# A change to a kernel

A Trainium2 kernel in raw Bass. Each change is traced through the code before it is run; then its result is given, and at the end why.

## The inputs

From the reference program:

~~~python
D_MODEL = 1024
BATCH = 1
SEQ = 1024
DEPTH = 1
CHUNK = 64
WINDOW = 128
WIN_CHUNKS = WINDOW // CHUNK
HEAD_DIM = 64
N_Q_HEADS = 8
N_KV_HEADS = 2
GQA_GROUP = N_Q_HEADS // N_KV_HEADS
ATTN_WIDTH = N_Q_HEADS * HEAD_DIM
KV_WIDTH = N_KV_HEADS * HEAD_DIM
ROPE_THETA = 10000.0
SSM_WIDTH = D_MODEL // 2
SSM_GROUP = 16
SSM_GROUPS = SSM_WIDTH // SSM_GROUP
SSM_STATE = 64
DT_MIN = 0.001
DT_MAX = 0.1
MEM_LEN = 256
X_HEADS = 4
X_HEAD_DIM = 128
X_WIDTH = X_HEADS * X_HEAD_DIM
N_BRANCH = 3
D_FF = 4 * D_MODEL
EPS = 1e-6
NEG_INF = -1e30
_IN_SIZES = [ATTN_WIDTH, KV_WIDTH, KV_WIDTH, SSM_WIDTH, X_WIDTH, N_BRANCH * D_MODEL]
_IN_SPLITS = [int(v) for v in np.cumsum(_IN_SIZES)[:-1]]
IN_COLS = int(sum(_IN_SIZES))
kernel_name = 'chunk_causal_hybrid_swa_s5_memxattn_block'
~~~

The reference program's inputs, by name, type and shape:

~~~text
x: float32 [1, 1024, 1024]
mem: float32 [1, 256, 1024]
positions: int32 [1, 1024]
g_mix_pre: float32 [1, 1024]
g_mix_post: float32 [1, 1024]
g_mem: float32 [1, 1024]
g_mlp_pre: float32 [1, 1024]
g_mlp_post: float32 [1, 1024]
sinks: float32 [1, 8]
w_in: float32 [1, 1024, 4864]
w_mem_kv: float32 [1, 1024, 1024]
ssm_A_re: float32 [1, 32, 64]
ssm_A_im: float32 [1, 32, 64]
ssm_log_dt: float32 [1, 32]
ssm_B_re: float32 [1, 32, 64, 16]
ssm_B_im: float32 [1, 32, 64, 16]
ssm_C_re: float32 [1, 32, 16, 64]
ssm_C_im: float32 [1, 32, 16, 64]
ssm_D: float32 [1, 512]
w_glu: float32 [1, 512, 1024]
w_branch_attn: float32 [1, 512, 1024]
w_branch_ssm: float32 [1, 512, 1024]
w_branch_mem: float32 [1, 512, 1024]
w_out: float32 [1, 1024, 1024]
w_up: float32 [1, 1024, 4096]
w_down: float32 [1, 4096, 1024]
~~~

## The kernel

This version passes the check below. Parts that the changes do not touch are left out, as marked.

~~~python
from contextlib import ExitStack, contextmanager
import numpy as np
import concourse.bass as bass
from concourse import mybir
P = 128
D = 1024
L = 1024
KT = D // P
NT = L // P
MEM = 256
HD = 64
CH = 64
NCH = L // CH
W512 = 512
BT = W512 // P
XH = 4
DFF = 4096
EPS = 1e-6
STEP = 8
NC8 = L // STEP
NPAIR = 16
SG = 16
ST = 64
RP = 4
C_V, C_U, C_QX, C_G = 640, 768, 1280, 1792
# ... lines 26 to 32 stand in the diff
          ("glu", 16), ("mergeM", 16), ("mergeS", 16), ("out", 28), ("upA", 4), ("mlp", 192)]
OUT_ORDER = ["w0", "w1", "w2", "h0", "w3", "h1", "w4", "h2", "w5", "h3", "w6", "h4", "w7", "h5", "h6", "h7"]
FIRST = {}
_n = 0
for _name, _count in STAGES:
    FIRST[_name] = _n
# ... lines 39 to 45 left out
        c = float(np.floor(value / 2.0 ** (e - bits + 1)) * 2.0 ** (e - bits + 1))
        out.append(c)
        value -= c
    return out + [float(np.float32(value))]
# ... lines 50 to 55 stand in the diff
def pv_event(g, part):
    if part < 2:
        return part if g == 0 else 2 + 3 * (g - 1) + part
    return 4 + 3 * g if g < 7 else 23
# ... lines 60 to 70 left out
def hybrid_layer(nc, a, out):
    f32, f32r, i32 = mybir.dt.float32, mybir.dt.float32r, mybir.dt.int32
    ALU, ACT, AX = mybir.AluOpType, mybir.ActivationFunctionType, mybir.AxisListType
    add, sub, mul = ALU.add, ALU.subtract, ALU.mult
    ctx = ExitStack()
    with ctx:
        def sb(name, shape, dt=f32, stack=ctx):
            return stack.enter_context(nc.sbuf_tensor(name, shape, dt))
        def sem(name):
            return ctx.enter_context(nc.semaphore(name))
# ... lines 81 to 94 left out
        ldt = sb("ldt", [NPAIR, 2])
        rho = sb("rho", [P, NPAIR])
        sb("pad", [P, 40])
        raw = sb("raw", [P, 2, UNIT])
        whi = sb("whi", [P, 2, UNIT], f32r)
        wlo = sb("wlo", [P, 2, UNIT], f32r)
        hThi = sb("hThi", [P, KT, L], f32r)
        hTlo = sb("hTlo", [P, KT, L], f32r)
        tok = sb("tok", [P, 4096])
        yst = sb("yst", [P, 4, 512])
        yst2 = yst[:, 0:2, :]
        second = yst[:, 2:4, :].rearrange("p a b -> p (a b)")
        cut = lambda lo, n: second[:, lo:lo + n]
        spar = cut(0, 48).rearrange("p (a k) -> p a k", a=3)
# ... lines 109 to 112 left out
        scr = sb("scr", [P, 2, 512])
        with ExitStack() as att:
            kmT = sb("kmT", [P, XH, MEM], f32, att)
            vm = sb("vm", [P, 2, W512], f32, att)
# ... lines 117 to 125 stand in the diff
                junk = ov("junk", [P, D])
            with overlay() as ov:
                prob = ov("prob", [P, 16, 512])
                pT = ov("pT", [P, 2, 2, 512])
# ... lines 130 to 132 left out
                with overlay() as ov2:
                    vwin = ov2("vwin", [P, NCH, P])
        with overlay() as ov:
            sB = ov("sB", [P, 2, NPAIR, SG])
# ... lines 137 to 143 left out
            wT = ov("wT", [P, 2, RP, P])
            uT = ov("uT", [P, 2 * RP, P])
            E = ov("E", [P, 2, RP, NC8])
            v5 = ov("v5", [P, 2, RP, NC8])
            z5 = ov("z5", [P, 2, RP, NC8])
            xs = ov("xs", [P, 2, RP, NC8])
            t1 = ov("t1", [P, 512])
            t2 = ov("t2", [P, 512])
            t3 = ov("t3", [P, 512])
            t4 = ov("t4", [P, 512])
        with overlay() as ov:
# ... lines 155 to 161 stand in the diff
        gl = [t[:, :, :, :].rearrange("p a b c -> p (a b) c") for t in (E, v5, z5, xs)]
        craw = z5[:, :, :, :].rearrange("p a r (d x) -> p a r d x", d=2)
        sload = scr[0:NPAIR, 0, 0:384].rearrange("p (a x) -> p a x", a=3)
        y_dram = nc.dram_tensor("y_scratch", (2, BT, P, L), f32, kind="Internal").ap()
        g_dram = nc.dram_tensor("gate_scratch", (3, KT, P, L), f32, kind="Internal").ap()
        x1_dram = nc.dram_tensor("x1_scratch", (L, D), f32, kind="Internal").ap()
        banks = [ctx.enter_context(nc.psum_tensor(f"bank{b}", [P, 512], f32)) for b in range(8)]
        bank_full = [sem(f"bank_full{b}") for b in range(8)]
        bank_free = [sem(f"bank_free{b}") for b in range(8)]
        w_loaded = [sem(f"w_loaded{s}") for s in range(2)]
        w_hi, w_lo = sem("w_hi"), sem("w_lo")
        consts = sem("consts")
        gains_in, gain2_in = sem("gains_in"), sem("gain2_in")
# ... lines 175 to 181 stand in the diff
        trig_arg, trig_done = sem("trig_arg"), sem("trig_done")
        x_exp, x_prob = sem("x_exp"), sem("x_prob")
        s_exp, s_prob, sink_arg, sink_exp = sem("s_exp"), sem("s_prob"), sem("sink_arg"), sem("sink_exp")
        turned, rope_done = sem("turned"), sem("rope_done")
        y_sent = [sem(f"y_sent{s}") for s in range(2)]
        g_sent = [sem(f"g_sent{s}") for s in range(2)]
        gate_in = [sem(f"gate_in{s}") for s in range(4)]
        y_loaded = [sem(f"y_loaded{s}") for s in range(4)]
        y_hi, y_lo = sem("y_hi"), sem("y_lo")
        s5_in, s5_small_in = sem("s5_in"), sem("s5_small_in")
        s5_near, s5_dt = sem("s5_near"), sem("s5_dt")
        s5_trig, s5_trig_done = sem("s5_trig"), sem("s5_trig_done")
        s5_x, s5_ca, s5_xs, s5_du, gelu_done = sem("s5_x"), sem("s5_ca"), sem("s5_xs"), sem("s5_du"), sem("gelu_done")
        acc_zero = sem("acc_zero")
        merged = sem("merged")
        m_hi, m_lo = sem("m_hi"), sem("m_lo")
        post_gains = sem("post_gains")
        x_back, x1_made, x1_sent, h2_made = [sem("x_back0"), sem("x_back1")], sem("x1_made"), sem("x1_sent"), sem("h2_made")
        sq_o, sq_x = sem("sq_o"), sem("sq_x")
        f_sq, f_hi, f_lo = sem("f_sq"), sem("f_hi"), sem("f_lo")
        sq_f = sem("sq_f")
        last_gain = sem("last_gain")
        x1_back = [sem(f"x1_back{s}") for s in range(3)]
        out_made, out_sent = sem("out_made"), [sem(f"out_sent{s}") for s in range(3)]
        chain = sem("chain")
        block = ctx.enter_context(nc.Block())
        def wait_free(eng, n, it=0, per=0):
            if n >= 8:
                eng.wait_ge(bank_free[n % 8], n // 8 + it * (per // 8))
        def wait_full(eng, n, it=0, per=0):
            eng.wait_ge(bank_full[n % 8], n // 8 + 1 + it * (per // 8))
        def wait_taken(eng, n, it=0, per=0):
            eng.wait_ge(bank_free[n % 8], n // 8 + 1 + it * (per // 8))
        def parts(u):
            if u in (U_OUT + 2, U_OUT + 3):
                h = slice(2 * (u - U_OUT - 2), 2 * (u - U_OUT - 2) + 2)
                return [y[:, h, :].rearrange("p a b -> p (a b)") for y in (yhi, ylo)]
            return [w[:, u % 2, :] for w in (whi, wlo)]
        def prep_hi(act, u, n_before, it=0, per=0, ev=0):
            dmas = 2 * (u // 2 + 1) + (2 if u >= U_Q else 0)
            act.wait_ge(w_loaded[u % 2], 16 * dmas + it * (16 * per))
            if n_before is not None:
                wait_full(act, n_before, it, ev)
# ... lines 225 to 231 stand in the diff
            return (whi[:, u % 2, :].rearrange("p (k c) -> p k c", c=w), wlo[:, u % 2, :].rearrange("p (k c) -> p k c", c=w))
# ... lines 233 to 240 stand in the diff
                v = raw[:, u % 2, :].rearrange("p (k c) -> p k c", k=kt)
                s = src.rearrange("(k p) c -> p k c", p=P)
                h = kt // 2
                return [(v[:, 0:h, :], s[:, 0:h, :]), (v[:, h:kt, :], s[:, h:kt, :])]
# ... lines 245 to 253 stand in the diff
                u = U_Q + s
                v = raw[:, u % 2, :].rearrange("p (k i j c) -> p k i j c", k=KT, i=2, j=2)
                src = w_in[:, 0:512].rearrange("(k p) (j i c) -> p k i j c", p=P, j=2, c=HD)
                load(u, [(v[:, :, i, j, :], src[:, :, 2 * s + i, j, :]) for i in range(2) for j in range(2)])
            load(U_KV, cols(U_KV, w_in[:, 512:768]))
            gate = lambda i: load(U_GATE[i], cols(U_GATE[i], w_in[:, C_G + 256 * i:C_G + 256 * (i + 1)]))
            gate(0)
            for s in range(2):
                load(U_U + s, cols(U_U + s, w_in[512 * s:512 * s + 512, C_U:C_U + W512], BT))
# ... lines 263 to 269 left out
            for s in range(2):
                u = U_GLU + s
                v = raw[:, u % 2, :].rearrange("p (k h c) -> p k h c", k=BT, h=2)
                src = a["w_glu"][0].rearrange("(k p) (h c) -> p k h c", p=P, h=2)
# ... lines 274 to 285 left out
            for t in range(NT):
                sp.wait_ge(out_made, t + 1)
                if t < NT - 1:
                    sp.dma_start(out[0, t * P:(t + 1) * P, :], tok[:, (1 + t % 3) * D:(2 + t % 3) * D]).then_inc(out_sent[t % 3], 16)
            c = (1 + (NT - 1) % 3) * D
            sp.dma_start(out[0, (NT - 1) * P:, 0:512], tok[:, c:c + 512]).then_inc(out_sent[1], 16)
            sp.wait_ge(out_made, NT + 1)
            sp.dma_start(out[0, (NT - 1) * P:, 512:D], tok[:, c + 512:c + D]).then_inc(out_sent[1], 16)
            for s, count in enumerate((3, 4, 2)):
                sp.wait_ge(out_sent[s], 16 * count)
        @block.gpsimd
        def _(pool):
            g = nc.gpsimd
            g.memset(ident[:, :], 0.0).then_inc(consts, 1)
            g.memset(halfpi[:, :], float(np.float32(np.pi / 2))).then_inc(consts, 1)
            pool.wait_ge(consts, 2)
# ... lines 302 to 318 stand in the diff
            sk = a["sinks"][0].rearrange("(c h) -> h c", h=2)
            for h in range(2):
                g.dma_start(sinkb[64 * h:64 * h + 64, :], sk[h].partition_broadcast(64), allow_slow_non_contiguous=True).then_inc(sinks_in, 16)
            def gates_out(i):
# ... lines 323 to 326 left out
            for q in range(8):
                wait_taken(pool, FIRST["xpv"] + pv_event(q, 2))
# ... lines 329 to 340 left out
            g.dma_start(Dbc[:, :], a["ssm_D"][0].partition_broadcast(P)).then_inc(s5_in, 16)
            gates_out(2)
            pool.wait_ge(s5_in, 112)
            for r in range(4):
                for e in range(2):
                    wait_taken(pool, FIRST[f"s5a{r}"] + e)
                sl = uc[:, 8 * r:8 * r + 8, :, :]
                dd = Dbc[:, P * r:P * r + P].rearrange("p (g c) -> p g c", c=SG).unsqueeze(2).to_broadcast([P, 8, STEP, SG])
                g.tensor_tensor(sl, sl, dd, mul).then_inc(s5_du, 1)
                pool.wait_ge(s5_x, r + 1)
                for kind, odd, power in ((0, 0, 1), (0, 1, 0), (1, 0, 0)):
                    for ri in range(2):
                        dst = near[:, kind, ri, :, :].rearrange("p a (m j c) -> p a m j c", j=2, c=SG)[:, :, :, odd, :]
                        src = Xp[:, ri, :, (7 - power) * SG:(8 - power) * SG].unsqueeze(2).to_broadcast([P, RP, 4, SG])
                        g.tensor_copy(dst, src).then_inc(s5_near, 1)
                gates_out(3 + 2 * r)
                gates_out(4 + 2 * r)
            def y_piece(pc):
                if pc >= 4:
                    pool.wait_ge(y_lo, pc - 3)
                b, half, k = pc // 8, pc % 8 // 4, pc % 4
                g.dma_start(yst[:, k, :], y_dram[b, k, :, half * 512:half * 512 + 512]).then_inc(y_loaded[k], 16)
            def gate_back(i):
# ... lines 364 to 366 left out
                g.dma_start(tok[:, (i % 4) * L:(i % 4 + 1) * L], g_dram[b, i % 8]).then_inc(gate_in[i % 4], 16)
# ... lines 368 to 399 left out
            g.dma_start(tok[:, 0:D], a["g_mix_post"][0].partition_broadcast(P)).then_inc(post_gains, 16)
            pool.wait_ge(merged, 44)
            g.dma_start(tok[:, D:2 * D], a["g_mlp_pre"][0].partition_broadcast(P)).then_inc(post_gains, 16)
# ... lines 403 to 410 left out
            g.dma_start(tok[:, 0:D], a["g_mlp_post"][0].partition_broadcast(P)).then_inc(last_gain, 16)
# ... lines 412 to 415 left out
            def x1_load(t):
                g.dma_start(tok[:, (1 + t % 3) * D:(2 + t % 3) * D], x1_dram[t * P:(t + 1) * P, :]).then_inc(x1_back[t % 3], 16)
# ... lines 418 to 423 left out
        def _(act):
            A = nc.scalar
            def copy_out(n, dst, src=None):
                wait_full(act, n)
                A.activation(dst, banks[n % 8][:, :] if src is None else src, ACT.Copy).then_inc(bank_free[n % 8], 1)
            def square(idx):
# ... lines 430 to 483 stand in the diff
                    for m in range(4):
                        rows = slice(32 * m, 32 * m + 32)
                        ins = A.activation(sinT[rows, :], sinT[rows, :], ACT.Sin, scale=1.0 if m % 2 else -1.0)
                    ins.then_inc(trig_done, 1)
            act.wait_ge(s5_trig, 1)
            A.activation(small[:, 5, :], small[:, 5, :], ACT.Sin, scale=-1.0, bias=halfpi[:, 0:1]).then_inc(s5_trig_done, 1)
            A.activation(small[:, 4, :], small[:, 4, :], ACT.Sin).then_inc(s5_trig_done, 1)
            for e in range(16):
                wait_taken(act, FIRST["xsc"] + e)
                A.activation(prob[:, e, :], prob[:, e, :], ACT.Exp).then_inc(x_exp, 1)
            def turn(i):
                e = ROPE[i]
                src = qwin[:, e // 4, (e // 2) % 2, 8 * (e % 2):8 * (e % 2) + 8, :] if e < 8 else \
                    kT[:, 512 * (e % 2):512 * (e % 2) + 512].rearrange("p (n c) -> p n c", c=CH)
                dst = scr[:, i % 2, :].rearrange("p (n c) -> p n c", c=CH)
# ... lines 499 to 505 left out
            for s in range(2):
                n0 = FIRST["q"] + 4 * s
# ... lines 508 to 514 left out
            n0 = FIRST["kv"]
# ... lines 516 to 527 left out
            def gates(i, between=None):
                n0 = FIRST[f"g{i}"]
# ... lines 530 to 532 left out
                for gp in range(4 * i, 4 * i + 4):
# ... lines 534 to 537 left out
                    A.activation(scr[:, gp % 2, :], banks[n % 8][:, :], ACT.Sigmoid).then_inc(bank_free[n % 8], 1)
# ... lines 539 to 541 left out
            for e in range(16):
                act.wait_ge(sink_arg, e + 1)
                pe4 = prob[:, e, :].rearrange("p (s k) -> p s k", s=4)
                if e < 2:
                    A.activation(pe4[:, 0:2, 0:64], pe4[:, 0:2, 0:64], ACT.Exp)
                    A.activation(pe4[:, 2:4, :], pe4[:, 2:4, :], ACT.Exp).then_inc(s_exp, 1)
                else:
                    A.activation(prob[:, e, :], prob[:, e, :], ACT.Exp).then_inc(s_exp, 1)
            A.activation(sinkx[:, :, :], sinkx[:, :, :], ACT.Exp).then_inc(sink_exp, 1)
            n0 = FIRST["u"]
# ... lines 552 to 562 left out
            for ri in range(2):
                n = FIRST["spc"] + ri
                wait_full(act, n)
                src = banks[n % 8][:, :].rearrange("p (k g o) -> p g k o", g=2, o=SG)
                A.activation(cpk[0:64, ri, :, :], src[0:64, 0, :, :], ACT.Copy)
                A.activation(cpk[64:P, ri, :, :], src[64:P, 1, :, :], ACT.Copy).then_inc(bank_free[n % 8], 1)
            for r in range(4):
                n0 = FIRST[f"s5a{r}"]
# ... lines 571 to 575 left out
                for e in range(2):
                    n = FIRST[f"s5m{r}"] + e
                    wait_full(act, n)
                    for m in range(4):
                        rows = slice(32 * m, 32 * m + 32)
                        src = banks[n % 8][rows, :].rearrange("p (b x) -> p b x", b=4)[:, :, 0:P - 32 * m]
                        dst = Mt[rows, :, :].rearrange("p (q g) x -> p g q x", g=2)[:, e, :, 32 * m:P]
# ... lines 583 to 585 left out
            def y_piece(pc, hi):
                half, k = pc % 8 // 4, pc % 4
# ... lines 588 to 598 left out
            for e in range(8):
                n = FIRST["yg"] + e
                dst = hThi[:, e // 2, :].rearrange("p (c i) -> p i c", i=STEP)[:, 4 * (e % 2):4 * (e % 2) + 4, :]
# ... lines 602 to 609 left out
            for s in range(2):
                n0 = FIRST["glu"] + 8 * s
# ... lines 612 to 665 left out
            def mlp(it, first, last):
                if not first:
                    prep_hi(act, U_MLP + 1, FIRST["mlp"] - 1, it, 4, 24)
                for pc, (s, c, h) in enumerate(UP_FIRST if first else UP_LATER):
# ... lines 670 to 678 left out
                    A.activation(scr[:, pc % 2, :], banks[n % 8][:, :], ACT.Relu).then_inc(bank_free[n % 8], 1)
                    act.wait_ge(f_sq, it * 8 + pc + 1)
                    A.activation(yhi[:, 2 * s + c, h * 512:h * 512 + 512], yst[:, pc % 4, :], ACT.Copy).then_inc(f_hi, 1)
# ... lines 682 to 700 left out
        def _(dve):
# ... lines 702 to 719 left out
            def reduce_angle(x, k):
                do(V.tensor_scalar(k, x, float(np.float32(1 / (2 * np.pi))), MAGIC, mul, add))
                do(V.tensor_scalar(k, k, MAGIC, None, sub))
# ... lines 723 to 726 left out
            def cmul(o, x, y, t):
                mark(V.tensor_tensor(t[0], x[0], y[0], mul))
                mark(V.tensor_tensor(t[1], x[1], y[1], mul))
                mark(V.tensor_tensor(t[2], x[0], y[1], mul))
                mark(V.tensor_tensor(t[3], x[1], y[0], mul))
                settle()
# ... lines 733 to 740 stand in the diff
                dve.wait_ge(square_sum, 2 * pair + 2)
                mark(V.tensor_scalar(v, sumsq[:, c], 1.0 / D, EPS, mul, add))
                mark(V.tensor_scalar(nv, sumsq[:, c], -0.5 / D, -0.5 * EPS, mul, add))
                settle()
                do(V.tensor_scalar(y.bitcast(i32), v.bitcast(i32), -0.5, RSQRT_SEED, mul, add))
                for _ in range(3):
                    do(V.tensor_tensor(t, y, y, mul))
                    do(V.tensor_tensor(t, t, nv, mul))
                    do(V.scalar_tensor_tensor(out=y, in0=t, scalar=1.5, in1=y, op0=add, op1=mul))
            def norm_h(idx):
                if idx >= 2:
                    for e in range(2):
                        wait_full(dve, norm_event(idx - 2, e))
                if idx in (0, 2):
                    dve.wait_ge(gain2_in if idx else gains_in, 16)
                V.scalar_tensor_tensor(out=hst[:, idx % 2, :], in0=xtile(idx), scalar=rs[:, idx:idx + 1],
                                       in1=(gmem if idx < 2 else gpre)[:, :], op0=mul, op1=mul).then_inc(h_made, 1)
# ... lines 758 to 788 stand in the diff
            reduce_angle(sinT[:, :], cosT[:, :])
            dve.sem_inc(trig_arg, 1)
            sm = [small[:, k, :] for k in range(12)]
            def exp_exact(o, x, t):
# ... lines 793 to 795 left out
                do(V.tensor_scalar(k, k, MAGIC, None, sub))
# ... lines 797 to 807 left out
            wait_taken(dve, FIRST["spar"])
# ... lines 809 to 817 left out
            for e in range(16):
# ... lines 819 to 824 left out
                V.scalar_tensor_tensor(out=prob[:, e, :].rearrange("p (h m) -> p h m", h=2), in0=ps, scalar=XS,
                                       in1=m2.unsqueeze(2).to_broadcast([P, 2, MEM]), op0=mul, op1=sub).then_inc(bank_free[n % 8], 1)
            def x_normalise(e):
# ... lines 828 to 832 left out
                V.tensor_tensor(pe2, pe2, d2.unsqueeze(2).to_broadcast([P, 2, MEM]), mul).then_inc(x_prob, 1)
# ... lines 834 to 839 left out
            def rope(i):
                e = ROPE[i]
                half = slice((e % 2) * 512, (e % 2) * 512 + 512)
# ... lines 843 to 971 left out
            for r in range(4):
# ... lines 973 to 998 left out
                for e in range(2):
# ... lines 1000 to 1009 left out
                    dve.sem_inc(bank_free[n % 8], 1)
# ... lines 1011 to 1025 left out
                for e in range(2):
                    n = FIRST[f"s5y{r}"] + e
                    dst = uc[:, 8 * r:8 * r + 8, :, :].rearrange("p (q g) i o -> p g q (i o)", g=2)[:, e]
                    wait_full(dve, n)
                    V.tensor_tensor(dst, banks[n % 8][:, :].rearrange("p (q x) -> p q x", q=4), dst, add).then_inc(bank_free[n % 8], 1)
            prep_lo(dve, U_GATE[11] + 1)
            def y_piece(pc, hi, lo):
                half, k = pc % 8 // 4, pc % 4
                h = slice(half * 512, half * 512 + 512)
                dve.wait_ge(y_hi, pc + 1)
                V.tensor_tensor(lo[:, k, h], yst[:, k, :], hi[:, k, h].bitcast(f32), sub).then_inc(y_lo, 1)
            for pc in range(8):
                y_piece(pc, yhi, ylo)
# ... lines 1039 to 1045 stand in the diff
                for j in range(8):
                    n, d, h = FIRST["mergeA"] + 8 * s + j, 4 * s + j // 2, slice((j % 2) * 512, (j % 2) * 512 + 512)
                    if j % 2 == 0:
                        dve.wait_ge(gate_in[d % 4], 16 * (s + 1))
                    wait_full(dve, n)
                    V.tensor_tensor(acc[:, d, h], banks[n % 8][:, :], tok[:, (d % 4) * L + h.start:(d % 4) * L + h.stop], mul)\
                        .then_inc(merged, 1)
                    dve.wait_ge(merged, 8 * s + j + 1)
                    dve.sem_inc(bank_free[n % 8], 1)
                    if s:
                        y_piece(8 + j, hThi[:, 4:8, :], hTlo[:, 4:8, :])
            for s in range(2):
                prep_lo(dve, U_GLU + s + 1)
                for j in range(4):
# ... lines 1060 to 1063 left out
                    V.tensor_tensor(yst[:, j, :], banks[n % 8][:, :], scr[:, j % 2, :], mul).then_inc(bank_free[n % 8], 1)
                    dve.wait_ge(y_hi, 16 + 4 * s + j + 1)
                    V.tensor_tensor(ylo[:, 2 * s + j // 2, h], yst[:, j, :], yhi[:, 2 * s + j // 2, h].bitcast(f32), sub).then_inc(y_lo, 1)
            def m_lo_part(k):
                dve.wait_ge(m_hi, k + 1)
                V.tensor_tensor(hTlo[:, k, :], acc[:, k, :], hThi[:, k, :].bitcast(f32), sub).then_inc(m_lo, 1)
            for b, (stage, u) in enumerate((("mergeM", U_MERGE_M), ("mergeS", U_MERGE_S))):
                dve.wait_ge(merged, 16 * (b + 1))
                for s in range(2):
                    prep_lo(dve, u + s + 1)
                    for j in range(8):
# ... lines 1075 to 1078 left out
                        V.tensor_tensor(scr[:, j % 2, :], banks[n % 8][:, :], tok[:, (d % 4) * L + h.start:(d % 4) * L + h.stop], mul)\
                            .then_inc(bank_free[n % 8], 1)
# ... lines 1081 to 1098 left out
            def h2(t):
# ... lines 1100 to 1103 left out
                rstd(sumsq[:, 18 + t:19 + t])
                V.scalar_tensor_tensor(out=tok[:, (2 + t % 2) * D:(3 + t % 2) * D], in0=yx[:, t % 2, :], scalar=stat[:, 1:2],
                                       in1=tok[:, D:2 * D], op0=mul, op1=mul).then_inc(h2_made, 1)
            def h2_lo(t):
# ... lines 1108 to 1114 stand in the diff
            for step in OUT_ORDER[:-2]:
                t = int(step[1])
                if step[0] == "w":
                    if t == 7:
                        prep_lo(dve, U_MLP)
                        prep_lo(dve, U_MLP + 1)
# ... lines 1121 to 1128 left out
            def mlp(it, first, last):
                if not first:
                    prep_lo(dve, U_MLP + 1, it, 4)
                for pc, (s, c, hf) in enumerate(UP_FIRST if first else UP_LATER):
# ... lines 1133 to 1138 left out
                    V.tensor_tensor(yst[:, pc % 4, :], scr[:, pc % 2, :], scr[:, pc % 2, :], mul).then_inc(f_sq, 1)
                    dve.wait_ge(f_hi, it * 8 + pc + 1)
                    V.tensor_tensor(ylo[:, ct, h], yst[:, pc % 4, :], yhi[:, ct, h].bitcast(f32), sub).then_inc(f_lo, 1)
# ... lines 1142 to 1144 left out
                for s in range(2):
                    if s:
                        prep_lo(dve, U_MLP + 4, it, 4)
                    for t in range(NT):
# ... lines 1149 to 1153 left out
                        V.tensor_tensor(acc[:, t, h], banks[n % 8][:, :], acc[:, t, h], add).then_inc(bank_free[n % 8], 1)
# ... lines 1155 to 1181 left out
            for i, (t, s) in enumerate(LAST_DOWN):
                n, h = n_last + i, slice(s * 512, s * 512 + 512)
                wait_full(dve, n)
                V.tensor_tensor(acc[:, t, h], banks[n % 8][:, :], acc[:, t, h], add).then_inc(bank_free[n % 8], 1)
# ... lines 1186 to 1193 left out
        def _(pe):
            T = nc.tensor
            def product(dst, lhs, rhs, kt, start=True, stop=True, ready=None):
                for k in range(kt):
                    if ready:
                        ready(k)
                    for i, (p, q) in enumerate(((0, 0), (0, 1), (1, 0))):
                        ins = T.matmul(dst, lhs(k)[p], rhs(k)[q], start=start and k == 0 and i == 0,
# ... lines 1202 to 1210 stand in the diff
                    ins = T.transpose(banks[n % 8][:, i * P:i * P + P] if dsts is None else dsts[i], src, ident[:, :])
                ins.then_inc(bank_full[n % 8], 1)
            def norm_transposes(idx):
                pe.wait_ge(h_made, idx + 1)
                for e in range(2):
                    transposes(norm_event(idx, e), [hst[:, idx % 2, (4 * e + i) * P:(4 * e + i + 1) * P] for i in range(4)])
            hT = lambda sl: (lambda k: (hThi[:, k, sl], hTlo[:, k, sl]))
            half = lambda h: slice(h * 512, h * 512 + 512)
            pe.wait_ge(consts, 3)
            norm_transposes(0)
            norm_transposes(1)
# ... lines 1222 to 1244 stand in the diff
                for j in pieces:
                    n = n0 + j
# ... lines 1247 to 1266 stand in the diff
                for hh in range(2):
                    h = 2 * (e % 2) + hh
                    ins = T.matmul(banks[n % 8][:, hh * 256:hh * 256 + 256], tokq[:, h, (e // 2) * P:(e // 2 + 1) * P],
                                   kmT[:, h, :], start=True, stop=True)
                ins.then_inc(bank_full[n % 8], 1)
            for s in range(2):
                project(U_Q + s, FIRST["q"] + 4 * s)
            project(U_KV, FIRST["kv"])
# ... lines 1275 to 1281 left out
            for q in range(8):
# ... lines 1283 to 1285 left out
                for m in range(2):
                    wait_taken(pe, FIRST["xpv"] + pv_event(q, m))
# ... lines 1288 to 1291 left out
                ins.then_inc(bank_full[n % 8], 1)
            gates = lambda i, pieces=range(4): project(U_GATE[i], FIRST[f"g{i}"], pieces)
            def window_scores(first):
                for e in range(first, first + 8, 2):
                    for j in range(2):
                        wait_free(pe, score_event(e + j))
                    for sl in range(4):
                        ch, pair = e + sl // 2, sl % 2
                        k0, nk = (0, 64) if ch == 0 else (64 * (ch - 1), P)
                        for j in range(2):
# ... lines 1302 to 1304 left out
                            if sl == 3:
                                ins.then_inc(bank_full[score_event(e + j) % 8], 1)
# ... lines 1307 to 1317 left out
            for s in range(2):
                u = U_U + s
                unit(u)
                hi, lo = wviews(u, BT)
                for i in range(STEP):
# ... lines 1323 to 1327 left out
                    if s:
                        ins.then_inc(bank_full[n % 8], 1)
            gates(1)
            pe.wait_ge(s_prob, 16)
            for e in range(4):
                wait_taken(pe, FIRST["vwin"] + e)
# ... lines 1334 to 1360 left out
            for r in range(4):
                n0 = FIRST[f"s5a{r}"]
# ... lines 1363 to 1383 left out
                halves = [slice(64 * g, 64 * g + 64) for g in range(2)]
# ... lines 1385 to 1401 left out
                cols = [slice(pr * P, pr * P + P) for pr in range(RP)]
# ... lines 1403 to 1419 left out
            def branch(stage, first, rhs, pieces):
                for s in range(2):
                    unit(first + s)
                    hi, lo = wviews(first + s, BT)
# ... lines 1424 to 1433 left out
            for s in range(2):
                u = U_GLU + s
                unit(u)
                hi, lo = wviews(u, BT)
# ... lines 1438 to 1480 left out
            def mlp(it, first, last):
                for pc, (s, cc, hf) in enumerate(UP_FIRST if first else UP_LATER):
# ... lines 1483 to 1490 left out
                    hi, lo = wviews(u, KT)
# ... lines 1492 to 1494 left out
                for i, (t, s) in enumerate(down):
# ... lines 1496 to 1498 left out
                    hi, lo = wviews(U_MLP + 2 + s, BT)
# ... lines 1500 to 1530 left out
~~~

## The check

Each version is built for the chip and then run in the instruction-level simulator with its race detector on. The run must end, and the outputs must be finite and agree with the reference within bounds. A version can fail by a data race, a semaphore race, a deadlock, NaN or inf, wrong values, a read of memory that it has not written, or a refusal by the build. The simulator fills memory that was never written with NaN and refuses most reads of bytes that still belong to an earlier tile. The race detector takes semaphore waits and drains, with what follows from them, as order. Queue order serves between TensorE's matmuls and transposes, except in the row-tile case below; on another engine it does not order a compute instruction's write after an earlier compute instruction's read, whatever the distance. It also counts as data races, when nothing orders them, two engines on one PSUM bank and 32-partition quadrant, reads included; two matmuls from different row tiles of one tiling mode into one bank and quadrant; and two Pool instructions in which different Q7 cores both read or both write the same 16 partitions, the cores being counted from each operand's start partition. A wait on an engine's compute instruction covers its earlier compute instructions. Most reads of SBUF or PSUM bytes last written under another tensor's name are refused, padding included.

## Change 1, to the kernel above

~~~diff
--- before.py
+++ after.py
@@ -26,7 +26,7 @@
 UNIT = 2048
 U_MEM, U_QX, U_Q, U_KV, U_U, U_MERGE_A, U_GLU, U_MERGE_M, U_MERGE_S, U_OUT, U_MLP = 0, 4, 6, 8, 10, 23, 25, 27, 29, 31, 35
 U_GATE = [9, 12, 13] + list(range(14, 23))
-STAGES = [("front", 28), ("spar", 1), ("qx", 8), ("xsc", 16), ("q", 8), ("kv", 4), ("xpv", 24), ("ssc0", 8), ("g0", 4), ("vwin", 4),
+STAGES = [("front", 24), ("qx", 12), ("spar", 1), ("xsc", 16), ("q", 8), ("kv", 4), ("xpv", 24), ("ssc0", 8), ("g0", 4), ("vwin", 4),
           ("ssc1", 8), ("u", 8), ("g1", 4), ("spv", 24), ("g2", 4), ("spc", 2), ("s5a0", 6), ("g3", 4),
           ("s5m0", 2), ("g4", 4), ("s5y0", 2), ("s5a1", 6), ("g5", 4), ("s5m1", 2), ("g6", 4), ("s5y1", 2), ("s5a2", 6),
           ("g7", 4), ("s5m2", 2), ("g8", 4), ("s5y2", 2), ("s5a3", 6), ("g9", 4), ("s5m3", 2), ("g10", 4), ("s5y3", 2), ("g11", 4), ("yg", 8), ("mergeA", 16),
@@ -50,6 +50,12 @@
 TWO_PI = _chunks_of(2 * np.pi, 8, 4)
 LN2 = _chunks_of(np.log(2.0), 12, 2)
 PI_DOWN = float(np.float32(3.1415925))
+def mem_event(s, i):
+    return 4 + i if s == 0 else 2 + 6 * s + 3 * i
+def norm_event(idx, e):
+    return (2 * idx if idx < 2 else 3 * idx if idx < 8 else 3 * idx + 1) + e
+def qx_event(s, m):
+    return 32 + m if s else 24 + 3 * m if m < 2 else 28 + m
 def score_event(e):
     return FIRST[f"ssc{e // 8}"] + e % 8
 ROPE = [0, 2, 4, 6, 8, 1, 3, 5, 7, 9]
@@ -117,9 +123,8 @@
             kT = sb("kT", [P, L], f32, att)
             vT = sb("vT", [P, L], f32, att)
             with overlay() as ov:
-                mThi = ov("mThi", [P, KT, MEM], f32r)
-                mTlo = ov("mTlo", [P, KT, MEM], f32r)
-                xst = ov("xst", [P, 3, D])
+                memT = ov("memT", [P, KT, MEM])
+                xst = ov("xst", [P, 5, D])
                 hst = ov("hst", [P, 2, D])
                 gpre = ov("gpre", [P, D])
                 gmem = ov("gmem", [P, D])
@@ -155,7 +160,10 @@
             yhi = ov("yhi", [P, BT, L], f32r)
             ylo = ov("ylo", [P, BT, L], f32r)
             acc = ov("acc", [P, KT, L])
-        xtile = lambda idx: xst[:, idx % 7, :] if idx % 7 < 3 else tok[:, (idx % 7 - 3) * D:(idx % 7 - 2) * D]
+        xtile = lambda idx: xst[:, idx % 9, :] if idx % 9 < 5 else tok[:, (idx % 9 - 5) * D:(idx % 9 - 4) * D]
+        def mem_w(s):
+            halves = [kT[:, :], vT[:, :]] if s == 2 else                 [(raw[:, s, :] if s < 2 else yst[:, :, :].rearrange("p a b -> p (a b)"))[:, h * 1024:h * 1024 + 1024] for h in range(2)]
+            return [v.rearrange("p (k c) -> p k c", k=KT // 2) for v in halves]
         qwin = tok[:, :].rearrange("p (a n h c) -> p a h n c", a=2, n=NCH, h=2)
         qflat = tok[:, :].rearrange("p (a n x) -> p a n x", a=2, n=NCH)
         uc = tok[:, :].rearrange("p (g i c) -> p g i c", g=32, i=STEP)
@@ -175,7 +183,7 @@
         pos_in = sem("pos_in")
         sinks_in = sem("sinks_in")
         mem_in = [sem(f"mem_in{s}") for s in range(2)]
-        tile_in = [sem(f"tile_in{s}") for s in range(7)]
+        tile_in = [sem(f"tile_in{s}") for s in range(9)]
         square_sum = sem("square_sum")
         h_made = sem("h_made")
         split_hi = sem("split_hi")
@@ -225,7 +233,7 @@
             nc.scalar.activation(parts(u)[0], raw[:, u % 2, :], ACT.Copy).then_inc(w_hi, 1)
         def prep_lo(dve, u, it=0, per=0):
             hi, lo = parts(u)
-            dve.wait_ge(w_hi, u + 1 + it * per)
+            dve.wait_ge(w_hi, u + 1 - U_QX + it * per)
             nc.vector.tensor_tensor(lo, raw[:, u % 2, :], hi.bitcast(f32), sub).then_inc(w_lo, 1)
         def wviews(u, kt):
             w = UNIT // kt
@@ -233,8 +241,10 @@
         @block.sync
         def _(sp):
             def load(u, pieces, it=0, per=0):
-                if u >= 2:
-                    sp.wait_ge(w_lo, u - 1 + it * per)
+                if u in (U_QX, U_QX + 1):
+                    wait_full(sp, mem_event(u - U_QX, 1))
+                elif u > U_QX:
+                    sp.wait_ge(w_lo, u - 1 - U_QX + it * per)
                 for dst, src in pieces:
                     sp.dma_start(dst, src).then_inc(w_loaded[u % 2], 16)
             def cols(u, src, kt=KT):
@@ -245,9 +255,18 @@
             for idx in range(2):
                 sp.dma_start(xst[:, idx, :], a["mem"][0][idx * P:(idx + 1) * P, :]).then_inc(mem_in[idx], 16)
             sp.dma_start(gmem[:, :], a["g_mem"][0].partition_broadcast(P)).then_inc(gains_in, 16)
-            w_in = a["w_in"][0]
+            w_in, x = a["w_in"][0], a["x"][0]
+            def x_tile(idx):
+                if idx == 9:
+                    sp.wait_ge(h_made, 1)
+                sp.dma_start(xtile(idx), x[(idx - 2) * P:(idx - 1) * P, :]).then_inc(tile_in[idx % 9], 16)
             for s in range(4):
-                load(U_MEM + s, cols(U_MEM + s, a["w_mem_kv"][0][:, s * 256:(s + 1) * 256]))
+                src = a["w_mem_kv"][0][:, s * 256:(s + 1) * 256].rearrange("(k p) c -> p k c", p=P)
+                load(U_MEM + s, [(v, src[:, 4 * h:4 * h + 4, :]) for h, v in enumerate(mem_w(s))])
+                for idx in (2 * s + 2, 2 * s + 3):
+                    x_tile(idx)
+                if s == 0:
+                    sp.dma_start(gpre[:, :], a["g_mix_pre"][0].partition_broadcast(P)).then_inc(gain2_in, 16)
             for s in range(2):
                 load(U_QX + s, cols(U_QX + s, w_in[:, C_QX + s * 256:C_QX + (s + 1) * 256]))
             for s in range(2):
@@ -302,17 +321,11 @@
             g.affine_select(out=ident[:, :], in_=ident[:, :], compare_op=ALU.not_equal, fill=1.0, base=0,
                             pattern=[[-1, P]], channel_multiplier=1).then_inc(consts, 1)
             x = a["x"][0]
-            pool.wait_ge(w_loaded[0], 32)
-            for idx in range(2, 10):
-                if idx >= 7:
-                    pool.wait_ge(h_made, idx - 6)
-                g.dma_start(xtile(idx), x[(idx - 2) * P:(idx - 1) * P, :]).then_inc(tile_in[idx % 7], 16)
-                if idx == 2:
-                    g.dma_start(gpre[:, :], a["g_mix_pre"][0].partition_broadcast(P)).then_inc(gain2_in, 16)
-                if idx == 3:
-                    for k, name in enumerate(("ssm_A_re", "ssm_A_im")):
-                        g.dma_start(sload[:, k, :], a[name][0].rearrange("(k g) p -> k (g p)", g=2)).then_inc(s5_small_in, 16)
-                    g.dma_start(ldt[:, :], a["ssm_log_dt"][0].rearrange("(k g) -> k g", g=2)).then_inc(s5_small_in, 16)
+            pool.wait_ge(tile_in[7], 16)
+            for k, name in enumerate(("ssm_A_re", "ssm_A_im")):
+                g.dma_start(sload[:, k, :], a[name][0].rearrange("(k g) p -> k (g p)", g=2)).then_inc(s5_small_in, 16)
+            g.dma_start(ldt[:, :], a["ssm_log_dt"][0].rearrange("(k g) -> k g", g=2)).then_inc(s5_small_in, 16)
+            wait_full(pool, mem_event(3, 1))
             g.dma_start(yst2[:, :, :].rearrange("p a b -> p (a b)").bitcast(i32),
                         a["positions"][0].partition_broadcast(P)).then_inc(pos_in, 16)
             g.dma_start(stat[:, 7:8], a["inv_freq"]).then_inc(pos_in, 16)
@@ -430,54 +443,53 @@
                 if idx < 2:
                     act.wait_ge(mem_in[idx], 16)
                 else:
-                    act.wait_ge(tile_in[idx % 7], 32 if idx == 9 else 16)
+                    act.wait_ge(tile_in[idx % 9], 16)
                 if idx:
                     act.wait_ge(square_sum, idx)
                 A.activation(junk[:, :], xtile(idx), ACT.Square, accum_out=sumsq[:, idx:idx + 1]).then_inc(square_sum, 1)
-            def norm_event(idx, e):
-                return FIRST["front"] + (2 * idx + e if idx < 2 else 6 + 6 * ((idx - 2) // 2) + 2 * ((idx - 2) % 2) + e)
             def norm_hi(idx):
                 for e in range(2):
                     n = norm_event(idx, e)
-                    dst = (mThi[:, 4 * e:4 * e + 4, idx * P:(idx + 1) * P] if idx < 2
-                           else hThi[:, 4 * e:4 * e + 4, (idx - 2) * P:(idx - 1) * P])
                     wait_full(act, n)
-                    A.activation(dst, banks[n % 8][:, :].rearrange("p (k t) -> p k t", k=4), ACT.Copy).then_inc(split_hi, 1)
+                    A.activation(hThi[:, 4 * e:4 * e + 4, (idx - 2) * P:(idx - 1) * P],
+                                 banks[n % 8][:, :].rearrange("p (k t) -> p k t", k=4), ACT.Copy).then_inc(split_hi, 1)
+            def memory(s, i):
+                n = mem_event(s, i)
+                dst = kmT[:, 2 * s + i, :] if s < 2 else vm[:, i, (s - 2) * 256:(s - 1) * 256]
+                copy_out(n, dst, banks[n % 8][:, 0:256])
+            tokq = tok[:, :].rearrange("p (i t) -> p i t", i=4)
             square(0)
             square(1)
-            prep_hi(act, 0, None)
-            norm_hi(0)
-            norm_hi(1)
-            square(2)
-            square(3)
-            prep_hi(act, 1, None)
-            square(4)
-            square(5)
-            for s in range(4):
-                n0 = FIRST["front"] + 4 + 6 * s
+            for e in range(2):
+                n = norm_event(0, e)
+                copy_out(n, memT[:, 4 * e:4 * e + 4, 0:P], banks[n % 8][:, :].rearrange("p (k t) -> p k t", k=4))
+            for idx in range(2, 6):
+                square(idx)
+            memory(0, 0)
+            memory(0, 1)
+            for s in range(1, 4):
                 for i in range(2):
-                    dst = kmT[:, 2 * s + i, :] if s < 2 else vm[:, i, (s - 2) * 256:(s - 1) * 256]
-                    copy_out(n0 + i, dst, banks[(n0 + i) % 8][:, 0:256])
-                prep_hi(act, s + 2, n0 + 1)
-                norm_hi(2 + 2 * s)
-                norm_hi(3 + 2 * s)
-                if s < 2:
-                    square(6 + 2 * s)
-                    square(7 + 2 * s)
-            tokq = tok[:, :].rearrange("p (i t) -> p i t", i=4)
+                    norm_hi(2 * s + i)
+                    if s < 3:
+                        square(4 + 2 * s + i)
+                    memory(s, i)
+            prep_hi(act, U_QX, None)
+            prep_hi(act, U_QX + 1, None)
+            for m in range(2):
+                copy_out(qx_event(0, m), tokq[:, m, 0:512])
+                norm_hi(8 + m)
             act.wait_ge(s5_small_in, 48)
             A.activation(sload[:, 2, :].rearrange("k (g p) -> k g p", g=2), ldt[:, :].unsqueeze(2).to_broadcast([NPAIR, 2, ST]),
                          ACT.Copy).then_inc(s5_dt, 1)
-            n = FIRST["spar"]
-            copy_out(n, spar[:, :, :].rearrange("p a b -> p (a b)"), banks[n % 8][:, 0:48])
-            for s in range(2):
-                n0 = FIRST["qx"] + 4 * s
+            for s in range(2):
                 if s:
-                    prep_hi(act, U_QX + s + 1, n0 - 1)
-                for i in range(2):
-                    for half in range(2):
-                        copy_out(n0 + 2 * i + half, tokq[:, 2 * s + i, half * 512:half * 512 + 512])
+                    prep_hi(act, U_QX + s + 1, qx_event(0, 3))
+                for m in range(0 if s else 2, 4):
+                    i, half = (m // 2, m % 2) if s else (m % 2, m // 2)
+                    copy_out(qx_event(s, m), tokq[:, 2 * s + i, half * 512:half * 512 + 512])
                 if s == 0:
+                    n = FIRST["spar"]
+                    copy_out(n, spar[:, :, :].rearrange("p a b -> p (a b)"), banks[n % 8][:, 0:48])
                     act.wait_ge(trig_arg, 1)
                     act.wait_ge(consts, 3)
                     A.activation(cosT[:, :], cosT[:, :], ACT.Sin, scale=-1.0, bias=halfpi[:, 0:1]).then_inc(trig_done, 1)
@@ -733,8 +745,6 @@
                 mark(V.tensor_tensor(o[0], t[0], t[1], sub))
                 mark(V.tensor_tensor(o[1], t[2], t[3], add))
                 settle()
-            def norm_event(idx, e):
-                return FIRST["front"] + (2 * idx + e if idx < 2 else 6 + 6 * ((idx - 2) // 2) + 2 * ((idx - 2) % 2) + e)
             def rstd2(pair):
                 c = slice(2 * pair, 2 * pair + 2)
                 y, v, nv, t = rs[:, c], stat[:, 0:2], stat[:, 2:4], stat[:, 4:6]
@@ -758,31 +768,31 @@
             def norm_lo(idx):
                 for e in range(2):
                     n = norm_event(idx, e)
-                    sl = (slice(None), slice(4 * e, 4 * e + 4), slice((idx % 2) * P, (idx % 2) * P + P) if idx < 2
-                          else slice((idx - 2) * P, (idx - 1) * P))
-                    hi, lo = (mThi, mTlo) if idx < 2 else (hThi, hTlo)
-                    dve.wait_ge(split_hi, 2 * idx + e + 1)
-                    V.tensor_tensor(lo[sl], banks[n % 8][:, :].rearrange("p (k t) -> p k t", k=4), hi[sl].bitcast(f32), sub)\
+                    sl = (slice(None), slice(4 * e, 4 * e + 4), slice((idx - 2) * P, (idx - 1) * P))
+                    dve.wait_ge(split_hi, 2 * (idx - 2) + e + 1)
+                    V.tensor_tensor(hTlo[sl], banks[n % 8][:, :].rearrange("p (k t) -> p k t", k=4), hThi[sl].bitcast(f32), sub)\
                         .then_inc(bank_free[n % 8], 1)
             rstd2(0)
             norm_h(0)
             norm_h(1)
-            prep_lo(dve, 0)
-            norm_lo(0)
-            norm_lo(1)
+            for e in range(2):
+                n = norm_event(1, e)
+                wait_full(dve, n)
+                V.tensor_copy(memT[:, 4 * e:4 * e + 4, P:2 * P], banks[n % 8][:, :].rearrange("p (k t) -> p k t", k=4))\
+                    .then_inc(bank_free[n % 8], 1)
             rstd2(1)
             norm_h(2)
             norm_h(3)
-            prep_lo(dve, 1)
-            for s in range(4):
-                if s < 3:
-                    rstd2(s + 2)
-                    norm_h(4 + 2 * s)
-                norm_lo(2 + 2 * s)
-                if s < 3:
-                    norm_h(5 + 2 * s)
-                norm_lo(3 + 2 * s)
-                prep_lo(dve, s + 2)
+            for idx in range(4, 10):
+                if idx % 2 == 0:
+                    rstd2(idx // 2)
+                norm_lo(idx - 2)
+                if idx == 9:
+                    prep_lo(dve, U_QX)
+                norm_h(idx)
+            prep_lo(dve, U_QX + 1)
+            norm_lo(8)
+            norm_lo(9)
             dve.wait_ge(pos_in, 32)
             dve.wait_ge(h_made, 10)
             do(V.tensor_scalar(sinT[:, :], yst2[:, :, :].rearrange("p a b -> p (a b)").bitcast(i32), stat[:, 7:8], None, mul))
@@ -1039,7 +1049,7 @@
             for e in range(8):
                 n = FIRST["yg"] + e
                 sl = [y[:, e // 2, :].rearrange("p (c i) -> p i c", i=STEP)[:, 4 * (e % 2):4 * (e % 2) + 4, :] for y in (hThi, hTlo)]
-                dve.wait_ge(split_hi, 20 + e + 1)
+                dve.wait_ge(split_hi, 16 + e + 1)
                 V.tensor_tensor(sl[1], banks[n % 8][:, :].rearrange("p (i c) -> p i c", i=4), sl[0].bitcast(f32), sub).then_inc(bank_free[n % 8], 1)
             for s in range(2):
                 prep_lo(dve, U_MERGE_A + s + 1)
@@ -1108,7 +1118,7 @@
                 for e in range(2):
                     n = out_event("h", t, e)
                     sl = (slice(None), slice(4 * e, 4 * e + 4), slice(t * P, (t + 1) * P))
-                    dve.wait_ge(split_hi, 28 + 2 * t + e + 1)
+                    dve.wait_ge(split_hi, 24 + 2 * t + e + 1)
                     V.tensor_tensor(hTlo[sl], banks[n % 8][:, :].rearrange("p (k t) -> p k t", k=4), hThi[sl].bitcast(f32), sub)\
                         .then_inc(bank_free[n % 8], 1)
             dve.wait_ge(post_gains, 32)
@@ -1202,9 +1212,7 @@
                                        stop=stop and k == kt - 1 and i == 2)
                 return ins
             def unit(u, it=0, per=0):
-                pe.wait_ge(w_lo, u + 1 + it * per)
-            def norm_event(idx, e):
-                return FIRST["front"] + (2 * idx + e if idx < 2 else 6 + 6 * ((idx - 2) // 2) + 2 * ((idx - 2) % 2) + e)
+                pe.wait_ge(w_lo, u + 1 - U_QX + it * per)
             def transposes(n, srcs, dsts=None):
                 wait_free(pe, n)
                 for i, src in enumerate(srcs):
@@ -1222,23 +1230,22 @@
             for idx in range(2):
                 for e in range(2):
                     wait_taken(pe, norm_event(idx, e))
-            for s in range(4):
-                n0 = FIRST["front"] + 4 + 6 * s
-                unit(s)
-                hi, lo = wviews(s, KT)
+            def memory(s, i):
+                pe.wait_ge(w_loaded[s % 2], 32 * (s // 2 + 1))
+                n = mem_event(s, i)
+                w, c = mem_w(s), slice(i * P, i * P + P)
+                wait_free(pe, n)
+                for k in range(KT):
+                    wk = w[k // 4][:, k % 4, :]
+                    ins = T.matmul(banks[n % 8][:, 0:256], wk[:, c] if s < 2 else memT[:, k, c], memT[:, k, :] if s < 2 else wk,
+                                   start=k == 0, stop=k == KT - 1)
+                ins.then_inc(bank_full[n % 8], 1)
+            memory(0, 0)
+            memory(0, 1)
+            for s in range(1, 4):
                 for i in range(2):
-                    n = n0 + i
-                    c = slice(i * P, i * P + P)
-                    wait_free(pe, n)
-                    if s < 2:
-                        ins = product(banks[n % 8][:, 0:256], lambda k: (hi[:, k, c], lo[:, k, c]),
-                                      lambda k: (mThi[:, k, :], mTlo[:, k, :]), KT)
-                    else:
-                        ins = product(banks[n % 8][:, 0:256], lambda k: (mThi[:, k, c], mTlo[:, k, c]),
-                                      lambda k: (hi[:, k, :], lo[:, k, :]), KT)
-                    ins.then_inc(bank_full[n % 8], 1)
-                norm_transposes(2 + 2 * s)
-                norm_transposes(3 + 2 * s)
+                    norm_transposes(2 * s + i)
+                    memory(s, i)
             def project(u, n0, pieces=range(4)):
                 unit(u)
                 w = [v.rearrange("p k (i c) -> p k i c", i=2) for v in wviews(u, KT)]
@@ -1247,20 +1254,35 @@
                     wait_free(pe, n)
                     product(banks[n % 8][:, :], lambda k: (w[0][:, k, j // 2], w[1][:, k, j // 2]), hT(half(j % 2)), KT)\
                         .then_inc(bank_full[n % 8], 1)
+            def project_half(m):
+                n = qx_event(0, m)
+                w = [v.rearrange("p k (i c) -> p k i c", i=2) for v in wviews(U_QX, KT)]
+                wait_free(pe, n)
+                product(banks[n % 8][:, :], lambda k: (w[0][:, k, m % 2], w[1][:, k, m % 2]), hT(half(m // 2)), KT)\
+                    .then_inc(bank_full[n % 8], 1)
+            for idx in range(2, 6):
+                for e in range(2):
+                    wait_taken(pe, norm_event(idx, e))
+            unit(U_QX)
+            for m in range(2):
+                project_half(m)
+                norm_transposes(8 + m)
+            for idx in range(6, 10):
+                for e in range(2):
+                    wait_taken(pe, norm_event(idx, e))
+            for m in range(2, 4):
+                project_half(m)
             pe.wait_ge(s5_dt, 1)
             n = FIRST["spar"]
             wait_free(pe, n)
             for k in range(3):
                 ins = T.transpose(banks[n % 8][:, 16 * k:16 * k + 16], sload[:, k, :], ident[0:NPAIR, 0:NPAIR])
             ins.then_inc(bank_full[n % 8], 1)
-            for idx in range(2, 10):
-                for e in range(2):
-                    wait_taken(pe, norm_event(idx, e))
-            for s in range(2):
-                project(U_QX + s, FIRST["qx"] + 4 * s)
+            project(U_QX + 1, qx_event(1, 0))
             tokq = tok[:, :].rearrange("p (i t) -> p i t", i=4)
-            for n in range(FIRST["qx"], FIRST["qx"] + 8):
-                wait_taken(pe, n)
+            for s in range(2):
+                for m in range(4):
+                    wait_taken(pe, qx_event(s, m))
             for e in range(16):
                 n = FIRST["xsc"] + e
                 wait_free(pe, n)
~~~

### Trace

1. Hunks in order.
- STAGES: front 24, qx 12, spar 1, with spar moved after qx.
- New `mem_event`, `norm_event`, `qx_event`.
- `mThi`/`mTlo` are replaced by `memT`; `xst` goes from 3 to 5 tiles.
- `xtile` works modulo 9; `mem_w` places the four memory weight units in raw[0], raw[1], kT+vT and yst.
- `tile_in` has 9 semaphores.
- `prep_lo` and `unit` offset their counts by U_QX.
- SP `load` has new waits; the x tiles and gpre move from Pool to SP.
- Pool's wait for sload changes; positions wait on event 23.
- ACT, DVE and PE front sequences are rewritten; the split_hi constants 20 and 28 become 16 and 24.

2. Event numbering. norm: idx 0 gives 0,1; 1: 2,3; 2: 6,7; 3: 9,10; 4: 12,13; 5: 15,16; 6: 18,19; 7: 21,22; 8: 25,26; 9: 28,29. memory: 4,5; 8,11; 14,17; 20,23. qx: 24,27,30,31, then 32 to 35. spar is 36. All of 0 to 36 appear once, and the sum 37 equals the old 28+1+8, so later stages keep their numbers.

3. Does PE issue each bank's events in order? It issues 0..31, then 36, then 32..35. Event 36 is bank 4 (after 4, 12, 20, 28), while 32 to 35 are banks 0 to 3. The order within each bank holds, and ACT copies 36 before 32 in the same way.

4. Space. Old mThi+mTlo take 2×8192 bytes and xst 12288; new memT takes 8192 and xst 20480. Both sum to 28672 bytes per partition. No growth.

5. Are tiles overwritten too early? idx 9 lands in xst[0], where idx 0 lived. `sp.wait_ge(h_made, 1)` follows norm_h(0), which itself waited for square_sum 2. idx 5 to 8 lie in tok. ACT's first write there is the copy of event 24, whose matmul waits `unit(U_QX)`, w_lo ≥ 1. The DVE instruction behind that follows norm_h(8), so all tok tiles have been read.

6. hst slots: norm_h(idx) still waits for both transposes of idx-2 through `wait_full(dve, norm_event(idx - 2, e))`. split_hi now gets 16 increments before yg (idx 2..9), which fits `16 + e + 1`; eight more give 24 for h2.

7. Deadlock on the first trips? ACT runs square(0), square(1), copies 0,1, square(2..5), memory 4,5. PE's event 4 needs banks 0 to 3 taken: ACT takes 0,1 and DVE takes 2,3. rstd2(3) needs square(7), which comes after norm_hi(3); that needs norm_h(3), already past. rstd2(4) needs square(9), after norm_hi(5), and norm_h(5) is earlier on DVE. norm_transposes(9) needs norm_h(9), behind prep_lo(U_QX), which needs only prep_hi after memory(3,1), event 23. No cycle.

8. Operand legality of the memory matmuls: memT and the weights are both f32, K 128, N 256, output 256 columns within one bank, first k with `start=k == 0`. memT is written by ACT (columns 0:P) and DVE (P:2P), and PE waits `wait_taken(pe, norm_event(idx, e))` for all four. The xsc stage already multiplies plain f32 operands in this manner.

9. Weight arrival. PE waits `pe.wait_ge(w_loaded[s % 2], 32 * (s // 2 + 1))`: s=0 wants w_loaded[0] ≥ 32, s=1 wants w_loaded[1] ≥ 32, s=2 and s=3 want 64. SP's increments are `sp.dma_start(dst, src).then_inc(w_loaded[u % 2], 16)`, two pieces per unit. Is s=2 held back until PE has passed the wait for s=0? Inside `load` the tests are `if u in (U_QX, U_QX + 1)` and `elif u > U_QX`; U_QX is 4. For u = 0, 1, 2, 3 neither applies, so there is no wait.

10. What else on SP stands between unit 0 and unit 2? x_tile(2), x_tile(3), the gpre DMA, unit 1, x_tile(4), x_tile(5). x_tile waits only for idx 9, issued after unit 3. SP therefore issues the four DMAs that increment w_loaded[0], two into raw[0] and two into kT/vT, with no wait between them. Likewise four on w_loaded[1], into raw[1] and yst.

11. Does queue order make the first 32 belong to unit 0? The Trainium skill's DMA page says completion is not FIFO per issuing engine, and that with two DMAs in flight on one semaphore a wait can pass on the later one's early engine increments. With up to 64 arriving on w_loaded[0], ≥ 32 can be met by, for instance, one piece of unit 0 and one of unit 2, or partial counts of all four. PE would then read raw[0] before it has landed. The removed line `if u >= 2: sp.wait_ge(w_lo, u - 1 + it * per)` used to hold unit 2 behind unit 0's split.

12. Second instance: U_QX also increments w_loaded[0], behind `wait_full(sp, mem_event(0, 1))`, event 5. Event 5 follows only the wait for 32, not unit 2's arrival, so PE's wait for 64 can be met partly by U_QX. prep_hi(4) wants 6×16 = 96, the total of all, so that one is sound.

13. Other shared semaphores nearby: tile_in is one per tile, mem_in one per tile, gains_in and gain2_in are separate. s5_small_in is waited for at its full 48 and pos_in at its full 32. Only w_loaded for the memory units breaks this form.

14. Remaining places. Positions overwrite yst after event 23, by which PE has finished unit 3's reads. kT and vT are rewritten by the later kv stage, after event 17's consumers. The load of U_QX into raw[0] waits for event 5 and U_QX+1 into raw[1] for event 11; those close the buffer reuse. `load(U_Q)` waits for w_lo ≥ 1, the split of unit 4. prep_hi(U_Q) waits for event 31, the last reader of whi[0].

15. Weighing. Numbering, buffers and slots close. The w_loaded waits of PE at 32 and 64 can be met by different DMAs' increments, on both semaphores. This holds on every schedule as an ordering fault, even where the arrival times happen to be kind. The consequence would be an early read of raw[0], itself a data race, but its root and first sign is the ambiguous wait. The forecast is a semaphore race, with a data race on the weight buffer as the nearest alternative.

Verdict before the run: it fails with a semaphore race (chance of passing: 9 in 100).

### Result

The version failed with a semaphore race.

~~~text
SemaphoreRace: PE (I-4359) waits for semaphore $116 w_loaded0 >= 32, which can be met by SP (I-55) (incremented it to 16), SP (I-56) (incremented it to 32) and also by SP (I-64) (incremented it to 48), SP (I-65) (incremented it to 64): on hardware the wait may pass after either.
~~~

## Trying a fix

Step 11 of the trace already found this fault. The message's SP (I-55) and (I-56) are unit 0's two DMAs and (I-64) and (I-65) are unit 2's, all on `w_loaded0`, where PE (I-4359) wants 32. Step 12's later wait for 64 and the odd units' `w_loaded[1]` need the same cure.

~~~diff
--- before.py
+++ after.py
@@ -185,4 +185,5 @@
         mem_in = [sem(f"mem_in{s}") for s in range(2)]
         tile_in = [sem(f"tile_in{s}") for s in range(9)]
+        mem_w_in = [sem(f"mem_w_in{s}") for s in range(2)]
         square_sum = sem("square_sum")
         h_made = sem("h_made")
@@ -227,5 +228,5 @@
             return [w[:, u % 2, :] for w in (whi, wlo)]
         def prep_hi(act, u, n_before, it=0, per=0, ev=0):
-            dmas = 2 * (u // 2 + 1) + (2 if u >= U_Q else 0)
+            dmas = 2 * (u // 2) + (2 if u >= U_Q else 0)
             act.wait_ge(w_loaded[u % 2], 16 * dmas + it * (16 * per))
             if n_before is not None:
@@ -246,6 +247,7 @@
                 elif u > U_QX:
                     sp.wait_ge(w_lo, u - 1 - U_QX + it * per)
+                landed = mem_w_in[u - 2] if u in (U_MEM + 2, U_MEM + 3) else w_loaded[u % 2]
                 for dst, src in pieces:
-                    sp.dma_start(dst, src).then_inc(w_loaded[u % 2], 16)
+                    sp.dma_start(dst, src).then_inc(landed, 16)
             def cols(u, src, kt=KT):
                 v = raw[:, u % 2, :].rearrange("p (k c) -> p k c", k=kt)
@@ -1232,5 +1234,5 @@
                     wait_taken(pe, norm_event(idx, e))
             def memory(s, i):
-                pe.wait_ge(w_loaded[s % 2], 32 * (s // 2 + 1))
+                pe.wait_ge(w_loaded[s] if s < 2 else mem_w_in[s - 2], 32)
                 n = mem_event(s, i)
                 w, c = mem_w(s), slice(i * P, i * P + P)
~~~

Units 2 and 3 now count alone to 32, so their early loads stay. Units 0 and 1 keep `w_loaded`; U_QX and U_QX + 1 add to it only after events 5 and 11, behind PE's waits. `prep_hi` drops two DMAs per slot: 64 for unit 4, 128 for unit 6, as issued. Two more semaphores should fit. The risks are a `w_loaded` count in a left-out line and a second fault hidden behind this one, such as a use of `yst` while unit 3 lies there. Chance of passing: 77 in 100.

The patched version passed the check.

The pass shows that the new totals hold, left-out lines included, and that `yst` brought no second fault; a chip was not tried. The patch cures the fault: units 2 and 3 count apart, and units 0, 1, U_QX and U_QX + 1 keep `w_loaded` in an order that events 5 and 11 secure. It adds no wait, gives up no early load and costs two semaphores. No other printed place needs mending.

## Why change 1 failed

A wait for a count of DMA increments is sound only if each increment that it did not count is ordered after the wait, or after the increments that it counted. The Trainium skill's page on DMA gives the hardware side: two DMAs in flight on one semaphore can satisfy the earlier one's wait early, with stale reads seen on trn2. Before the change, `if u >= 2:` held unit 2 until unit 0 was split. With that wait gone, unit 2's increments can meet PE's wait for 32, and a chip could read raw[0] before it has landed (not run).

The trace in hindsight. The forecast was right, and steps 9 to 11 decided it. The numbering of steps 2 and 3, the 28672 bytes of step 4 and the 96 of step 12 recount correctly; in the patched version that total is 64. Step 12's second instance, the wait for 64 met partly by U_QX, is not in the message. The patched version does not have it, since unit 2 counts on `mem_w_in[0]`, apart from `w_loaded[0]`. The passing run also settles, for the simulator, the deadlock and buffer-reuse questions of steps 5, 7 and 14.

To carry over. When a change drops the wait that kept a second DMA from being issued before the first was consumed, check whether both increment one semaphore, and whether any wait below the full outstanding total remains.
